# A change to a kernel

A Trainium2 kernel in raw Bass. Each change is traced through the code before it is run; then its result is given, and at the end why.

## The inputs

From the reference program:

~~~python
D_MODEL = 1024
BATCH = 1
SEQ = 256
DEPTH = 1
M_HEADS = 4
M_V_WIDTH = 2 * D_MODEL
M_QK_WIDTH = D_MODEL
M_DV = M_V_WIDTH // M_HEADS
M_DK = M_QK_WIDTH // M_HEADS
M_CHUNK = 128
CONV_K = 4
A_HEADS = D_MODEL // 128
A_DH = 64
A_QK_WIDTH = A_HEADS * 2 * A_DH
A_V_WIDTH = A_HEADS * 2 * A_DH
Q_BLOCK = 128
REL_BUCKETS = 32
REL_MAX_DIST = 128
EPS = 1e-6
SPLITS = (M_QK_WIDTH, M_QK_WIDTH, M_V_WIDTH, M_V_WIDTH, M_V_WIDTH, M_HEADS, M_HEADS,
          A_QK_WIDTH, A_QK_WIDTH, A_V_WIDTH, A_V_WIDTH, D_MODEL, D_MODEL)
N_IN = 3 * M_QK_WIDTH - M_QK_WIDTH + 3 * M_V_WIDTH + 2 * M_HEADS + 2 * A_QK_WIDTH + 2 * A_V_WIDTH + 2 * D_MODEL
GRID_W = 64
CTX_LEN = 256
CONV_WIDTH = D_MODEL // 2
RET_HEADS = 4
RET_HEAD_DIM = (D_MODEL - CONV_WIDTH) // RET_HEADS
RET_WIDTH = RET_HEADS * RET_HEAD_DIM
MIX_WIDTH = CONV_WIDTH + RET_WIDTH
RET_CHUNK = 128
ROPE_BASE = 10000.0
N_EXPERTS = 16
EC_CAPACITY_FACTOR = 2
D_EXPERT = 2 * D_MODEL
RMS_EPS = 1e-6
GN_EPS = 1e-6
def setup_inputs(seed=0):
    out = dict(first_inputs(seed))
    for name, value in second_inputs(seed + 1).items():
        if name != "x":
            out[name + "_2"] = value
    return out
def setup_inputs(seed=0):
    import zlib
    import numpy as np
    out = dict(_drawn_inputs(seed))
    spreads = {}
    factors = {'conv_b': 8.0,
     'lam_q1': 8.0,
     'lam_q2': 8.0,
     'anorm_g': 3.077,
     'post_ffn_g_2': 4.016,
     'conv_b_2': 3.101,
     'ret_norm_g_2': 2.87,
     'b_router_2': 8.0}
    for name, (base, spread) in spreads.items():
        noise = np.random.default_rng([zlib.crc32(name.encode()), seed]).standard_normal(out[name].shape)
        drawn = base * np.exp(spread * noise) if base else spread * noise
        out[name] = __import__('jax').numpy.asarray(drawn.astype(out[name].dtype))
    for name, factor in factors.items():
        out[name] = (out[name] * factor).astype(out[name].dtype)
    return out
~~~

## The kernel

This version passes the check below. Parts that the changes do not touch are left out, as marked.

~~~python
from contextlib import ExitStack
import math
import numpy as np
import concourse.bass as bass
from concourse import mybir
F32 = mybir.dt.float32
F32R = mybir.dt.float32r
ALU = mybir.AluOpType
ACT = mybir.ActivationFunctionType
AX = mybir.AxisListType.X
P = 128
T = 256
NT = T // P
D = 1024
KD = D // P
W = 512
MH, MDV, MDK = 4, 512, 256
AH, ADH = 8, 64
RH, RD = 4, 128
NBUCKET, MAXDIST = 32, 128
NE, CAP, DE = 16, 32, 2048
# ... lines 22 to 26 left out
SPLITS = (1024, 1024, 2048, 2048, 2048, MH, MH, 1024, 1024, 1024, 1024, 1024, 1024)
QM, KM, VM, OM, ZM, IM, FM, QA, KA, VA, ZA, GM, GA = (sum(SPLITS[:i]) for i in range(13))
CB2, CC2, CX2, Q2, K2, V2, G2 = (W * i for i in range(7))
ROWS, COLS, CONST, EARLY, LATE = {}, {}, {}, {}, {}
def _lay(table, *items):
    at = 0
    for name, n in items:
        table[name] = (at, n)
# ... lines 35 to 53 left out
    early = np.zeros((P, EARLY["all"][1]), np.float32)
# ... lines 55 to 84 left out
SLOTS = (
# ... lines 86 to 135 left out
    after = {}
# ... lines 137 to 144 left out
def _bank_uses():
# ... lines 146 to 148 left out
    for s, (name, *_) in enumerate(SLOTS):
        a, b = pair_of(s)
# ... lines 151 to 159 stand in the diff
        misc[6] += [f"ML1_{h}"]
# ... lines 161 to 171 stand in the diff
        misc[5].append(f"HF{2 * h + 1}")
# ... lines 173 to 199 left out
    for b in misc:
        uses[b] += misc[b]
# ... lines 202 to 207 stand in the diff
class Order:
# ... lines 209 to 218 left out
def build(nc, dram, out):
    ctx = ExitStack()
    with ctx:
        sems = {}
        def S(name):
            if name not in sems:
                sems[name] = ctx.enter_context(nc.semaphore(name))
            return sems[name]
        FULL = [S(f"full{b}") for b in range(8)]
        FREE = [S(f"free{b}") for b in range(8)]
        def full(name):
            return FULL[USE[name][0]], USE[name][1] + 1
        def free(name):
            return FREE[USE[name][0]], USE[name][1] + 1
        MEM_AT = 16512
        RING_AT, WS_AT, HT_AT, X_AT, ARENA_AT, KEEP_AT = 0, 32, 64, 80, 88, 200
# ... lines 235 to 244 left out
        def at(kb, *shape, dtype=F32):
            return buf(ARENA_AT + kb, *shape, dtype=dtype)
        kept = [0]
        def small(*shape, dtype=F32):
            n = int(np.prod(shape))
            v = buf(KEEP_AT + kept[0] / KB, *shape, dtype=dtype)
            kept[0] += (n + 7) // 8 * 8
            assert kept[0] <= 1998
            return v
        ps = ctx.enter_context(nc.psum_tensor("ps", [P, 8, W], F32))
# ... lines 255 to 258 left out
        HTH, HTL = buf(HT_AT, KD, T, dtype=F32R), buf(HT_AT + 8, KD, T, dtype=F32R)
        X = buf(X_AT, NT, D)
        const, cols = small(CONST["all"][1]), small(COLS["all"][1])
        wr = small(KD, NE)
        brt, table, lg, lgs, lt1, lt2 = small(NE), small(AH), small(2 * RH), small(2 * RH), small(2 * RH), small(2 * RH)
        cst, crep, crep2 = small(3 * KD), small(KD, 32), small(KD, 32)
        gate_pow, ones = small(16), small(2)
        SH, GS, SH2, GS2, SHC, GSC, ag = (small(KD) for _ in range(7))
# ... lines 267 to 269 left out
        hssq, assq, csq = small(NT * MH), small(NT * AH), small(NT)
        xsq, gmean, gsq = small(2, NT), small(NT * RH), small(NT * RH)
        wfb = small(2, NT, RH)
        msq, hsq, mrs, osq = small(NT, 2), small(NT), small(NT), small(NT)
# ... lines 274 to 280 stand in the diff
        def row(name):
            a, m = ROWS[name]
            return dram["rows"][a:a + m]
        ident, iota, causal = (part(const, CONST, n) for n in ("ident", "iota", "causal"))
        cw = part(cols, COLS, "conv_w").rearrange("p (j c) -> p j c", j=4)
# ... lines 286 to 291 stand in the diff
        HM = at(16, NT, 2 * D)
        ET, PT = at(32, MH, 3 * P), [at(38 + 1.5 * i, 3 * P) for i in range(2)]
        MODT = [at(43, W), at(45, W), at(47, W)]
        AJ = at(49, T)
# ... lines 296 to 302 stand in the diff
        TA = [at(102 + 2 * i, W) for i in range(3)]
        brow, lam4 = at(102, 2 * T)[0:AH, :], at(104, 4 * ADH)
        ABIAS, AGAIN = at(108, W), at(110, W)
        SGM, SGA = at(0, NT, D), at(8, NT, D)
# ... lines 307 to 313 stand in the diff
        late = at(32, LATE["all"][1])
        SC2R, GG2 = at(20, D), at(108, D)
# ... lines 316 to 319 left out
        KC, VC, KF = at(90, NT, W), at(94, NT, W), [at(98 + 4 * i, NT, W) for i in range(2)]
# ... lines 321 to 420 left out
        def _(e):
            opened = {b: 0 for b in range(8)}
            def begin(name):
                b, i = USE[name]
                assert opened[b] == i, (name, opened[b], i)
                opened[b] += 1
                if i:
                    e.wait_ge(FREE[b], i)
                return b
            def mm(o, lhsT, rhs, start, stop):
                return e.matmul(o, lhsT, rhs, start=start, stop=stop, skip_group_check=True)
            def flip(o, i):
                k = i.shape[0]
                return e.transpose(o, i, ident[0:k, 0:k])
# ... lines 435 to 440 left out
            def half(g, ts):
                s, kp, first, last, step = HALVES[g]
                name, kind, w, c0, of = SLOTS[s]
# ... lines 444 to 451 left out
                if kind == "N":
                    for t in ts:
# ... lines 454 to 459 left out
                        if last:
                            ins.then_inc(FULL[bank], 1)
                else:
                    for kk in range(2):
                        k = 2 * kp + kk
                        for j in range(4):
                            bank, js = pair_of(s)[j // 2], slice(j * P, (j + 1) * P)
# ... lines 467 to 470 left out
                            if last and kk == 1 and j % 2 == 1:
                                ins.then_inc(FULL[bank], 1)
                if not last and ts[-1] == NT - 1:
                    ins.then_inc(S("p_half"), 1)
            def ada(a):
                w, c0, groups, kt, q = ada_chunk(a)
# ... lines 477 to 481 left out
                e.wait_ge(S("v_crep"), 1)
                slot = ring_ada[kt - 1][LOAD_AT["ada", a] % RING]
                for kk in range(kt):
                    k = q * kt + kk
# ... lines 486 to 503 stand in the diff
                e.wait_ge(S("a_gf"), 1)
# ... lines 505 to 507 left out
                ins.then_inc(FULL[6], 1)
            def gate_rows(i):
# ... lines 510 to 513 left out
                ins.then_inc(FULL[b], 1)
            def bias_turn(j):
                b = begin(f"BT{j}")
                e.wait_ge(S("brev_in"), 16)
                mm(ps[:, b, :], part(early, EARLY, "mirror"), BREV[:, 2 * j:2 * j + 2, :].rearrange("p a b -> p (a b)"),
                   True, True).then_inc(FULL[b], 1)
# ... lines 520 to 554 left out
            def attn_flips(h):
                e.wait_ge(S("v_am"), h + 1)
                begin(f"FL{h}")
                for j in range(3):
                    ins = flip(ps[:, 6, j * P:(j + 1) * P], AM[h % 2][:, j * P:(j + 1) * P])
                ins.then_inc(FULL[6], 1)
# ... lines 561 to 570 left out
            def states(d):
                b = begin(f"ST{d}")
                e.wait_ge(S("v_kf"), d + 1)
                for name in ("CVa", "CVb"):
                    e.wait_ge(*free(name))
                for h in range(RH):
                    hs = slice(h * RD, (h + 1) * RD)
                    for t in range(NT):
                        ins = mm(ps[:, b, hs], KF[d][:, t, hs], VC[:, t, hs], t == 0, t == NT - 1)
                ins.then_inc(FULL[b], 1)
            def ret_scores(h):
# ... lines 582 to 587 left out
                ins.then_inc(FULL[b], 1)
            def ret_values(h):
# ... lines 590 to 597 left out
                for nt in range(NT):
# ... lines 599 to 603 left out
                    if h == RH - 1:
                        ins.then_inc(FULL[6 + nt], 1)
            e.wait_ge(S("const_in"), 16)
            e.wait_ge(S("v_xn"), NT)
# ... lines 608 to 619 stand in the diff
                if ts[-1] != NT - 1:
                    continue
# ... lines 622 to 649 stand in the diff
                    begin("R1F")
# ... lines 651 to 653 left out
                    ins.then_inc(FULL[6], 1)
# ... lines 655 to 667 left out
                if s in (31, 32) and c == 1:
                    n = s - 31
# ... lines 670 to 698 stand in the diff
                if (s, c) == (41, 0):
# ... lines 700 to 708 left out
            for t in range(NT):
                e.wait_ge(S("v_h2"), t + 1)
                for g in range(2):
# ... lines 712 to 714 left out
                    ins.then_inc(FULL[b], 1)
# ... lines 716 to 721 left out
                ins.then_inc(FULL[b], 1)
# ... lines 723 to 794 left out
        def _(e):
            order = Order(e, S("a_own"))
            def act(o, i, f, scale=1.0, bias=0.0, accum=None, to=None):
                if order.behind:
                    e.wait_ge(*order.behind)
                mark = order.mark(to)
                if accum is None:
                    e.activation(o, i, f, bias=bias, scale=scale).then_inc(mark[0], 1)
                else:
                    e.activation(o, i, f, bias=bias, scale=scale, accum_out=accum).then_inc(mark[0], 1)
                order.behind = mark
            def copy(o, i, to=None, scale=1.0):
                act(o, i, ACT.Copy, scale=scale, to=to)
# ... lines 808 to 815 left out
            def modulate_hi(name, dst, gs, sh):
                q, b = int(name[2]), USE[name][0]
                if q % 2 == 0:
                    e.wait_ge(*full(name))
                    for i in range(2):
                        k = 2 * q + i
                        act(HS[0][:, i * T:(i + 1) * T], ps[:, b, i * T:(i + 1) * T], ACT.Identity, scale=gs[:, k:k + 1],
                            bias=sh[:, k:k + 1], to=free(name) if i else None)
# ... lines 824 to 840 left out
            def columns(name, o, scale=1.0):
                for i in range(2):
# ... lines 843 to 856 stand in the diff
                two = dst[:, c0 % KD:c0 % KD + 4, :].rearrange("p a b -> p (a b)")
# ... lines 858 to 867 left out
            e.dma_start(cols, dram["cols"]).then_inc(S("cols_in"), 16)
            e.dma_start(const, dram["const"]).then_inc(S("const_in"), 16)
# ... lines 870 to 872 left out
            for t in range(NT):
                act(XJ[:, t, :], X[:, t, :], ACT.Square, accum=csq[:, t:t + 1], to=S("a_xsq"))
            e.wait_ge(S("v_ls1"), 1)
# ... lines 876 to 882 stand in the diff
            e.wait_ge(*free("R0"))
            for q in range(4):
                if q == 2:
                    e.wait_ge(S("v_mod"), 1)
                modulate_hi(f"XT{q}", HTH, GS, SH)
            hi(2)
            for g in range(NHALF):
                s, c = HALVES[g][4]
# ... lines 891 to 916 stand in the diff
                    columns(f"QA{(s - 9) // 2}", QAT[:, 2 * (s - 9):2 * (s - 9) + 4, :], scale=ADH ** -0.5)
# ... lines 918 to 920 left out
                    rows(f"VA{s - 13}", lambda t: VAN[:, t, (s - 13) * W:(s - 12) * W])
# ... lines 922 to 928 stand in the diff
                if 14 <= s < 22 and c == 1:
                    h = s - 14
                    e.wait_ge(*full(f"AV{h}"))
# ... lines 932 to 938 stand in the diff
                    for m in range(2):
# ... lines 940 to 944 left out
                if 19 <= s < 23 and c == 1:
                    n = s - 19
                    for t in range(NT):
# ... lines 948 to 955 stand in the diff
                if s in (27, 28) and c == 0:
# ... lines 957 to 961 left out
                if s in (27, 28) and c == 2:
# ... lines 963 to 972 stand in the diff
# ... lines 973 to 982 left out
                if (s, c) == (34, 2):
# ... lines 984 to 991 stand in the diff
                if (s, c) == (35, 0):
# ... lines 993 to 1000 stand in the diff
                    e.wait_ge(S("v_wt"), h + 1)
                    act(WT[:, h, :], WT[:, h, :], ACT.Exp)
                    act(XI[:, 0, h, :], part(late, LATE, "n1"), ACT.Exp, scale=lgs[:, h:h + 1])
# ... lines 1004 to 1027 stand in the diff
                if (s, c) == (40, 0):
# ... lines 1029 to 1042 left out
                if (s, c) == (43, 1):
                    for q in range(2):
                        e.wait_ge(*free("CB" + "ab"[q]))
# ... lines 1046 to 1090 left out
        def _(e):
            order = Order(e, S("v_own"))
            def tt(o, a, b, op, to=None):
                if order.behind:
                    e.wait_ge(*order.behind)
                mark = order.mark(to)
                e.tensor_tensor(o, a, b, op).then_inc(mark[0], 1)
                order.behind = mark
            def ts(o, a, s1, s2, op0, op1=None, to=None):
                if order.behind:
                    e.wait_ge(*order.behind)
                mark = order.mark(to)
                if op1 is None:
                    e.tensor_scalar(o, a, s1, None, op0).then_inc(mark[0], 1)
                else:
                    e.tensor_scalar(o, a, s1, s2, op0, op1).then_inc(mark[0], 1)
                order.behind = mark
            def stt(o, a, s, b, op0, op1, to=None):
                if order.behind:
                    e.wait_ge(*order.behind)
                mark = order.mark(to)
                e.scalar_tensor_tensor(out=o, in0=a, scalar=s, in1=b, op0=op0, op1=op1).then_inc(mark[0], 1)
                order.behind = mark
            def recip(o, a, to=None):
                if order.behind:
                    e.wait_ge(*order.behind)
                mark = order.mark(to)
                e.reciprocal(o, a).then_inc(mark[0], 1)
                order.behind = mark
            def copy(o, a, to=None):
                if order.behind:
                    e.wait_ge(*order.behind)
                mark = order.mark(to)
                e.tensor_copy(o, a).then_inc(mark[0], 1)
                order.behind = mark
# ... lines 1126 to 1163 left out
            def scaled_lo(name, dst, hi, k, g):
# ... lines 1165 to 1168 left out
                for i in range(2):
                    stt(dst[:, k + i, :], ps[:, b, i * T:(i + 1) * T], g[:, k + i:k + i + 1], hi[:, k + i, :].bitcast(F32),
# ... lines 1171 to 1184 stand in the diff
                stt(o, x, 0.0, o, ALU.min, ALU.subtract, to=to)
# ... lines 1186 to 1193 left out
            e.wait_ge(S("a_xsq"), NT)
            ts(csq, csq, 1.0 / D, EPS, ALU.mult, ALU.add, to=S("v_pow"))
# ... lines 1196 to 1210 stand in the diff
            neglam = lamv[:, 0:1]
            ts(neglam, neglam, LAM_INIT, None, ALU.subtract)
            e.wait_ge(S("a_wif"), 1)
            tt(WIF[1], wif, WIF[0].bitcast(F32), ALU.subtract, to=S("v_wif"))
# ... lines 1215 to 1223 stand in the diff
            modulate("XT3", GS, SH)
# ... lines 1225 to 1232 stand in the diff
                    e.wait_ge(S("a_conv"), 4 * ("Q0", "K0", "Q1", "K1").index(name) + j // 2 * 2 + 2)
                    for back in (1, 2, 3):
                        stt(o[:, back:T], v[:, 0:T - back], cw[:, 3 - back, c:c + 1], o[:, back:T], ALU.mult, ALU.add,
                            to=free(n) if back == 3 and j % 2 else None)
# ... lines 1237 to 1271 left out
            def attn_maps(h):
                L, am = LG[h % 2], AM[h % 2]
                e.wait_ge(S("a_exp"), h + 1)
                recip(sm, sm)
                ts(sm[:, 1, :], sm[:, 1, :], neglam, None, ALU.mult)
                for q, (a, b) in enumerate(((0, T), (T, T + P))):
                    ts(L[:, 1, a:b], L[:, 1, a:b], sm[:, 1, q:q + 1], None, ALU.mult)
                    stt(am[:, a:b], L[:, 0, a:b], sm[:, 0, q:q + 1], L[:, 1, a:b], ALU.mult, ALU.add, to=S("v_am") if q else None)
            def rotary(x, cn, sn, i):
# ... lines 1281 to 1295 left out
            wn = part(late, LATE, "wn").rearrange("p (a t) -> p a t", a=2)
# ... lines 1297 to 1322 stand in the diff
                if (s, c) == (6, 1):
                    e.wait_ge(*full("GF"))
# ... lines 1325 to 1351 left out
                if (s, c) == (21, 3):
                    e.wait_ge(*full("R1F"))
                    v = ps[:, 6, :].rearrange("p (b n j) -> p n b j", b=4, n=4)
                    for pick, sh, gs in ((0, SH2, GS2), (16, SHC, GSC)):
# ... lines 1356 to 1359 left out
                        stt(gs, gs, 1.0, part(cols, COLS, "pre_mix_g"), ALU.add, ALU.mult,
# ... lines 1361 to 1374 stand in the diff
                    n = s - 19
                    for t in range(NT):
                        u = 2 * n + t
                        e.wait_ge(*free(f"O{n}" + "ab"[t]))
                        hm = HM[:, t, n * W:(n + 1) * W]
                        tt(hm, hm, TA[u % 3], ALU.mult, to=S("v_og"))
                if (s, c) == (22, 2):
                    e.wait_ge(S("a_hssq"), 2 * MH)
                    ts(hssq, hssq, 1.0 / MDV, EPS, ALU.mult, ALU.add, to=S("v_pow"))
                if 23 <= s < 27 and c == 0:
# ... lines 1385 to 1387 left out
                    for t in range(NT):
                        u = 8 + 2 * n + t
                        e.wait_ge(*free(f"Z{n}" + "ab"[t]))
                        hm = HM[:, t, n * W:(n + 1) * W]
                        stt(hm, hm, hssq[:, NT * n + t:NT * n + t + 1], TA[u % 3], ALU.mult, ALU.mult, to=S("v_z"))
                if s in (27, 28) and c == 0:
                    n = s - 27
                    for t in range(NT):
                        u = 16 + 2 * n + t
                        e.wait_ge(*free(f"ZA{n}" + "ab"[t]))
# ... lines 1398 to 1449 left out
                if (s, c) == (35, 0):
# ... lines 1451 to 1460 stand in the diff
                if s == 30 and c or (s, c) == (31, 0):
                    q = c - 1 if s == 30 else 3
# ... lines 1463 to 1491 stand in the diff
                               to=S("v_wfb") if d and t else None)
                if s == 38 and c:
# ... lines 1494 to 1515 stand in the diff
                    tt(RP[h % 2], ps[:, 4 + h % 2, :].rearrange("p (a b) -> p a b", a=NT),
# ... lines 1517 to 1655 left out
        def _(e):
            done = [0]
            def power(n, v):
                e.wait_ge(S("v_pow"), n)
                if done[0]:
                    e.wait_ge(S("g_own"), done[0])
                e.tensor_tensor(v, v, gate_pow[:, 0:v.shape[1]], ALU.pow).then_inc(S("g_pow"), 1)
            def load(o, i, name):
                e.dma_start(o, i).then_inc(S(name), 16)
            e.memset(gate_pow, -0.5).then_inc(S("g_own"), 1)
            e.memset(ones, 1.0).then_inc(S("g_own"), 1)
# ... lines 1667 to 1673 stand in the diff
            load(wr, dram["w_router"].rearrange("(k p) n -> p k n", p=P), "router_in")
            load(brt, row("b_router").partition_broadcast(P), "router_in")
            toep = dram["toeplitz"]
            e.wait_ge(*free("BROW"))
# ... lines 1678 to 1682 left out
            def rows_out(tile, groups, at_):
                for n in range(groups):
                    e.dma_start(dram["mods"][at_ + n * W:at_ + (n + 1) * W].unsqueeze(0), tile[32 * n:32 * n + 1, :]).then_inc(S("mods"), 16)
# ... lines 1686 to 1689 left out
            e.wait_ge(*full(f"ML1_{MH - 1}"))
            load(late, dram["late"], "late_in")
            e.wait_ge(*full(f"FL{AH - 1}"))
# ... lines 1693 to 1695 left out
            load(AGAIN, dram["ada_gain"][:, W:2 * W], "again_in")
            rows_out(MODT[2], 4, D)
            power(2, assq)
            power(3, hssq)
            e.wait_ge(S("v_modt"), 2)
            rows_out(MODT[0], 4, 3 * D)
            power(4, csq)
            e.wait_ge(*full("PA1b"))
            e.wait_ge(S("mods"), 160)
            for i, (o, name) in enumerate(((GATE, "gate_in"), (G1, "mix_in"), (SH2R, "mix_in"))):
                load(o, dram["mods"][i * D:(i + 1) * D].partition_broadcast(P), name)
# ... lines 1707 to 1726 left out
def arrange(inputs):
# ... lines 1728 to 1740 left out
    cols = np.zeros((P, COLS["all"][1]), np.float32)
# ... lines 1742 to 1764 left out
def program(nc, arrays):
    dram = {n: nc.dram_tensor(f"in_{n}", v.shape, F32, kind="ExternalInput").ap() for n, v in arrays.items()}
    dram["toeplitz"] = nc.dram_tensor("toeplitz", (AH * 2 * T,), F32, kind="Internal").ap()
    dram["mods"] = nc.dram_tensor("mods", (5 * D,), F32, kind="Internal").ap()
# ... lines 1769 to 1778 left out
~~~

## The check

Each version is built for the chip and then run in the instruction-level simulator with its race detector on. The run must end, and the outputs must be finite and agree with the reference within bounds. A version can fail by a data race, a semaphore race, a deadlock, NaN or inf, wrong values, a read of memory that it has not written, or a refusal by the build. The simulator fills memory that was never written with NaN and refuses most reads of bytes that still belong to an earlier tile.

## Change 1, to the kernel above

~~~diff
--- before.py
+++ after.py
@@ -151,9 +151,9 @@
         uses[a].append(name + "a")
         uses[b].append(name + "b")
     misc = {4: [], 5: [], 6: [], 7: ["R0", "R1", "R2", "R3", "R4"]}
-    misc[6] += ["BROW", "GATE", "GF"]
+    misc[6] += ["R0F", "GATE", "GF"]
     misc[4] += ["NM0", "BT0", "BT2"]
-    misc[5] += ["NM1", "BT1", "BT3"]
+    misc[5] += ["BROW", "NM1", "BT1", "BT3"]
     for h in range(MH):
         misc[4] += [f"SC{h}", f"DN{h}"]
         misc[5] += [f"ML0_{h}"]
@@ -161,11 +161,8 @@
     for h in range(AH):
         misc[4].append(f"AS0_{h}")
         misc[5].append(f"AS1_{h}")
-    for h in range(AH + 1):
-        if h < AH:
-            misc[6].append(f"FL{h}")
-        if h:
-            misc[6].append(f"AV{h - 1}")
+    for h in range(AH):
+        misc[6] += [f"FL{h}", f"AV{h}"]
     misc[6].append("R1F")
     for h in range(MH):
         misc[4].append(f"HF{2 * h}")
@@ -202,6 +199,7 @@
     return uses
 BANK_USES = _bank_uses()
 USE = {name: (b, i) for b, names in BANK_USES.items() for i, name in enumerate(names)}
+WT_STEPS = ((34, 3), (36, 3), (37, 0), (38, 0))
 NCH = 12
 E_SLOTS = 9
 E_ORDER = (66, "HT", 82, "ring2", "ring0", "WS0", "WS2", 50, 16)
@@ -274,7 +272,6 @@
         aff, rmax = small(NT, NE), small(NT)
         ONE = small(NT, CAP)
         own, over, same, rank = small(NT), small(NT), small(NT), small(NT)
-        WIF = [small(KD, 2 * MH, dtype=F32R) for _ in range(2)]
         def part(v, table_, name, rows=P):
             s, n = table_[name]
             return v[0:rows, s:s + n]
@@ -286,6 +283,7 @@
         cb, mg = part(cols, COLS, "conv_b"), part(cols, COLS, "mnorm_g")
         w2, b2 = part(cols, COLS, "conv_w_2").rearrange("p (j c) -> p j c", j=3), part(cols, COLS, "conv_b_2")
         ADA0 = [at(8 * k, 2048) for k in range(KD)]
+        MOD0 = at(82, W)
         XN, XJ = at(66, NT, D), at(74, NT, D)
         HS = [at(108 + 2 * i, W) for i in range(2)]
         QT, KT = at(0, KD, T), at(8, KD, T)
@@ -296,7 +294,7 @@
         QAT, KAT, VAN, BIAS = at(50, AH, T), at(58, AH, T), at(66, NT, D), at(74, AH, T)
         BREV, HA = at(82, AH, T), at(82, NT, D)
         early = at(90, EARLY["all"][1])
-        wif = at(96.5, KD, 2 * MH)
+        wif, WIF = at(96.5, KD, 36), [at(105 + 1.25 * i, KD, 36, dtype=F32R) for i in range(2)]
         gi, gf, gF, gt1, gt2 = (at(97 + i, T)[0:MH, :] for i in range(5))
         LG = [at(90 + 3 * i, 2, 3 * P) for i in range(2)]
         AM, AT = [at(96 + 1.5 * i, 3 * P) for i in range(2)], [at(99 + 1.5 * i, 3 * P) for i in range(2)]
@@ -307,7 +305,7 @@
         HMH, HML = at(50, 2 * KD, T, dtype=F32R), at(66, 2 * KD, T, dtype=F32R)
         HAH, HAL = at(16, KD, T, dtype=F32R), at(24, KD, T, dtype=F32R)
         YTH, YTL = at(50, KD, T, dtype=F32R), at(58, KD, T, dtype=F32R)
-        CXN, CJ = at(90, NT, D), at(82, NT, D)
+        CXN, CJ = at(90, NT, D), at(98, D)
         CTH, CTL = at(66, KD, T, dtype=F32R), at(74, KD, T, dtype=F32R)
         GATE, FG, G1, SH2R = at(16, D), at(20, D), at(24, D), at(28, D)
         XJ2, X2N = at(8, NT, D), at(0, NT, D)
@@ -486,18 +484,15 @@
                     for n_ in range(groups):
                         ins = mm(ps[32 * n_:32 * n_ + 32, 7, :], rep[:, k, :], slot[:, kk, n_ * W:(n_ + 1) * W], k == 0, k == KD - 1)
                 ins.then_inc(FULL[7] if a in ADA_LAST else S("p_ada"), 1)
-            def gates(j):
-                if j == 0:
-                    begin("GATE")
-                    e.wait_ge(S("v_wif"), 1)
-                js = slice(j * MH, (j + 1) * MH)
-                o = ps[0:MH, 6, j * T:(j + 1) * T]
+            def gates():
+                begin("GATE")
+                e.wait_ge(S("v_wif"), 1)
+                o = ps[0:36, 6, 0:T]
                 for k in range(KD):
-                    mm(o, WIF[0][:, k, js], HTH[:, k, :], j == 0 and k == 0, False)
-                    mm(o, WIF[0][:, k, js], HTL[:, k, :], False, False)
-                    ins = mm(o, WIF[1][:, k, js], HTH[:, k, :], False, k == KD - 1)
-                if j == 1:
-                    ins.then_inc(FULL[6], 1)
+                    mm(o, WIF[0][:, k, :], HTH[:, k, :], k == 0, False)
+                    mm(o, WIF[0][:, k, :], HTL[:, k, :], False, False)
+                    ins = mm(o, WIF[1][:, k, :], HTH[:, k, :], False, k == KD - 1)
+                ins.then_inc(FULL[6], 1)
             def gate_flips():
                 begin("GF")
                 e.wait_ge(S("v_gf"), 1)
@@ -608,12 +603,17 @@
             for q in range(4):
                 flip_pair(f"XT{q}", XN, 2 * q)
             begin("R0")
-            e.wait_ge(S("v_cst"), 1)
+            e.wait_ge(S("v_crep"), 1)
             for k in range(KD):
                 e.wait_ge(S(f"ada0_{k}"), 16)
-                for i in range(16):
-                    ins = mm(ps[:, 7, i:i + 1], ADA0[k][:, i * P:(i + 1) * P], cst[:, k:k + 1], k == 0 and i == 0, k == KD - 1)
+                for n in range(4):
+                    ins = mm(ps[32 * n:32 * n + 32, 7, :], crep[:, k, :], ADA0[k][:, n * W:(n + 1) * W], k == 0, k == KD - 1)
             ins.then_inc(FULL[7], 1)
+            begin("R0F")
+            e.wait_ge(*free("R0"))
+            for b in range(4):
+                ins = flip(ps[:, 6, b * P:(b + 1) * P], MOD0[:, b * P:(b + 1) * P])
+            ins.then_inc(FULL[6], 1)
             for g, ts in UNITS:
                 half(g, ts)
                 s, c = HALVES[g][4]
@@ -622,28 +622,28 @@
                 if (s, c) == (0, 0):
                     begin("BROW")
                     e.wait_ge(S("bias_in"), 32)
-                    mm(ps[0:AH, 6, :], table[0:NBUCKET, :], part(early, EARLY, "onehot", NBUCKET), True, True).then_inc(FULL[6], 1)
-                if s == 1 and c in (1, 2):
-                    gates(c - 1)
+                    mm(ps[0:AH, 5, :], table[0:NBUCKET, :], part(early, EARLY, "onehot", NBUCKET), True, True).then_inc(FULL[5], 1)
+                if (s, c) == (1, 1):
+                    gates()
                 if (s, c) == (6, 0):
                     gate_flips()
                 if (s, c) == (6, 1):
                     gate_rows(0)
                     gate_rows(1)
-                if (s, c) == (7, 1):
+                if (s, c) == (7, 0):
                     bias_turn(0)
                     bias_turn(1)
-                if (s, c) == (7, 3):
+                if (s, c) == (7, 2):
                     bias_turn(2)
                     bias_turn(3)
                 if 8 <= s < 12 and c == 0:
                     mlstm_scores(s - 8)
                 if 8 <= s < 12 and c == 2:
                     mlstm_values(s - 8)
-                if 13 <= s < 21 and c == 0:
-                    attn_flips(s - 13)
                 if 14 <= s < 22 and c == 0:
                     attn_values(s - 14)
+                if 13 <= s < 21 and c == 1:
+                    attn_flips(s - 13)
                 if 12 <= s < 20 and c == 1:
                     attn_scores(s - 12)
                 if (s, c) == (21, 2):
@@ -670,29 +670,28 @@
                     e.wait_ge(S("v_y"), 2 * n + 2)
                     flip_pair(f"YF{2 * n}", SGM, 4 * n)
                     flip_pair(f"YF{2 * n + 1}", SGM, 4 * n + 2)
-                if (s, c) == (35, 0):
+                if (s, c) == (35, 2):
                     e.wait_ge(S("v_x2n"), NT)
                     for q in range(4):
                         flip_pair(f"XF{q}", X2N, 2 * q)
-                if (s, c) == (38, 1):
+                if (s, c) == (38, 0):
                     e.wait_ge(S("v_rot"), 4)
                     flip_pair("QF0", QX, 0)
                     flip_pair("QF1", QX, 2)
-                if (s, c) == (39, 0):
+                if (s, c) == (39, 1):
                     e.wait_ge(S("v_rot"), 6)
                     flip_pair("KF0", KX, 0)
                     flip_pair("KF1", KX, 2)
-                if s == 39 and c in (1, 2):
-                    states(c - 1)
-                if (s, c) == (39, 2):
+                if s == 39 and c in (2, 3):
+                    states(c - 2)
+                if (s, c) == (39, 3):
                     ret_scores(0)
-                if (s, c) == (39, 3):
+                if (s, c) == (40, 0):
                     ret_scores(1)
-                if (s, c) == (40, 0):
+                if (s, c) == (40, 1):
                     ret_values(0)
-                if (s, c) == (40, 1):
+                if (s, c) == (40, 2):
                     ret_scores(2)
-                if (s, c) == (40, 2):
                     ret_values(1)
                 if (s, c) == (40, 3):
                     ret_scores(3)
@@ -843,14 +842,13 @@
                     n = name + "ab"[i]
                     e.wait_ge(*full(n))
                     copy(o[:, 2 * i:2 * i + 2, :].rearrange("p a b -> p (a b)"), ps[:, USE[n][0], :], to=free(n), scale=scale)
-            def conv(name, dst, c0):
-                for i in range(2):
-                    n = name + "ab"[i]
-                    e.wait_ge(*full(n))
-                    for j in range(2):
-                        c = c0 + 2 * i + j
-                        act(dst[:, c % KD, :], ps[:, USE[n][0], j * T:(j + 1) * T], ACT.Identity, scale=cw[:, 3, c:c + 1],
-                            bias=cb[:, c:c + 1], to=S("a_conv"))
+            def conv(name, dst, c0, i):
+                n = name + "ab"[i]
+                e.wait_ge(*full(n))
+                for j in range(2):
+                    c = c0 + 2 * i + j
+                    act(dst[:, c % KD, :], ps[:, USE[n][0], j * T:(j + 1) * T], ACT.Identity, scale=cw[:, 3, c:c + 1],
+                        bias=cb[:, c:c + 1], to=S("a_conv"))
             def conv_silu(name, dst, c0):
                 for i in range(2):
                     e.wait_ge(*free(name + "ab"[i]))
@@ -876,7 +874,7 @@
             act(lt1, lt1, ACT.Exp, scale=-1.0, to=S("a_ls1"))
             e.wait_ge(S("v_lam"), 1)
             act(lamv, lamv, ACT.Exp, to=S("a_lam"))
-            e.wait_ge(S("few_in"), 48)
+            e.wait_ge(S("few_in"), 64)
             copy(WIF[0], wif, to=S("a_wif"))
             for g in range(2):
                 hi(g)
@@ -891,26 +889,26 @@
                 hi(g + AHEAD)
                 if s in (1, 3, 5, 7):
                     name, dst, c0 = {1: ("Q0", QT, 0), 3: ("K0", KT, 8), 5: ("Q1", QT, 4), 7: ("K1", KT, 12)}[s]
-                    if c == 0:
-                        conv(name, dst, c0)
-                    if c == 2:
+                    if c < 2:
+                        conv(name, dst, c0, c)
+                    if c == 3:
                         conv_silu(name, dst, c0)
                 if s in (2, 4, 6, 8) and c == 0:
                     n = s // 2 - 1
                     rows(f"V{n}", lambda t: HM[:, t, n * W:(n + 1) * W])
-                if (s, c) == (2, 2):
+                if (s, c) == (2, 1):
                     e.wait_ge(S("v_gabs"), 1)
                     act(gt1, gt1, ACT.Exp, scale=-1.0, to=S("a_gabs"))
-                if (s, c) == (4, 2):
+                if (s, c) == (5, 0):
                     e.wait_ge(S("v_gm"), 1)
                     act(gf, gf, ACT.Exp, scale=-1.0, to=S("a_gf"))
-                if (s, c) in ((6, 3), (7, 1)):
+                if (s, c) in ((6, 3), (7, 0)):
                     for h in (0, 1) if s == 6 else (2, 3):
                         e.wait_ge(*free(f"NM{h // 2}"))
                         act(ET[:, h, 0:2 * P], ET[:, h, 0:2 * P], ACT.Exp, bias=ccol[:, 0, h:h + 1])
                         act(ET[:, h, 2 * P:3 * P], ET[:, h, 2 * P:3 * P], ACT.Exp, bias=ccol[:, 1, h:h + 1], to=S("a_et"))
-                if (s, c) in ((7, 3), (8, 1)):
-                    for j in (0, 1) if s == 7 else (2, 3):
+                if (s, c) in ((7, 1), (7, 3)):
+                    for j in (0, 1) if c == 1 else (2, 3):
                         e.wait_ge(*full(f"BT{j}"))
                         copy(BIAS[:, 2 * j:2 * j + 2, :].rearrange("p a b -> p (a b)"), ps[:, 4 + j % 2, :], to=free(f"BT{j}"))
                 if s in (9, 11) and c == 0:
@@ -922,7 +920,7 @@
                 if 15 <= s < 19 and c == 0:
                     n = (s - 15) % 2
                     rows(f"G{'MA'[(s - 15) // 2]}{n}", lambda t: (SGM, SGA)[(s - 15) // 2][:, t, n * W:(n + 1) * W])
-                if 13 <= s < 21 and c == 1:
+                if 13 <= s < 21 and c == 2:
                     h = s - 13
                     e.wait_ge(*full(f"FL{h}"))
                     copy(AT[h % 2], ps[:, 6, 0:3 * P], to=free(f"FL{h}"))
@@ -932,7 +930,7 @@
                     copy(HA[:, :, h * P:(h + 1) * P], ps[:, 6, 0:T].rearrange("p (t e) -> p t e", t=NT))
                     act(AJ[:, 0:P], ps[:, 6, 0:P], ACT.Square, accum=assq[:, h:h + 1])
                     act(AJ[:, P:T], ps[:, 6, P:T], ACT.Square, accum=assq[:, AH + h:AH + h + 1], to=free(f"AV{h}"))
-                if 12 <= s < 20 and c == 2:
+                if 12 <= s < 20 and c == 3:
                     h = s - 12
                     L = LG[h % 2]
                     e.wait_ge(S("v_mx"), h + 1)
@@ -948,8 +946,8 @@
                         u = 2 * n + t
                         e.wait_ge(S("v_og"), u + 1)
                         act(TA[u % 3], HM[:, t, n * W:(n + 1) * W], ACT.Square, accum=hssq[:, u:u + 1], to=S("a_hssq"))
-                if s in (20, 21) and c in (2, 3):
-                    dst = (SGM, SGA)[s - 20][:, c - 2, :]
+                if s in (21, 22) and c in (2, 3):
+                    dst = (SGM, SGA)[s - 21][:, c - 2, :]
                     act(dst, dst, ACT.Sigmoid, to=S("a_gate"))
                 if 23 <= s < 27 and c == 0:
                     gated(f"Z{s - 23}", 8 + 2 * (s - 23), ACT.Silu)
@@ -963,10 +961,10 @@
                     n = s - 27
                     for i in range(2):
                         scaled_hi(f"AF{2 * n + i}", HAH, 4 * n + 2 * i, ag)
-                if (s, c) == (29, 1):
+                if (s, c) == (24, 3):
                     e.wait_ge(S("cx_in"), 16)
                     for t in range(NT):
-                        act(CJ[:, t, :], CXN[:, t, :], ACT.Square, accum=csq[:, t:t + 1], to=S("a_xsq"))
+                        act(CJ, CXN[:, t, :], ACT.Square, accum=csq[:, t:t + 1], to=S("a_xsq"))
                 if s == 30 and c or (s, c) == (31, 0):
                     q = c - 1 if s == 30 else 3
                     if q == 2:
@@ -984,8 +982,8 @@
                     for t in range(NT):
                         e.wait_ge(S("v_x"), NT + t + 1)
                         act(XJ2[:, t, :], X[:, t, :], ACT.Square, accum=xsq[:, 1, t:t + 1], to=S("a_x"))
-                if s == 35 and c:
-                    for q in ((0, 1), (2,), (3,))[c - 1]:
+                if (s, c) in ((35, 3), (36, 0), (36, 1)):
+                    for q in (0, 1) if s == 35 else (2 + c,):
                         if q == 2:
                             e.wait_ge(S("v_mod"), 9)
                         modulate_hi(f"XF{q}", HTH, GS2, SH2)
@@ -993,8 +991,8 @@
                     rows("CK", lambda t: KC[:, t, :])
                 if (s, c) == (36, 0):
                     rows("CV", lambda t: VC[:, t, :])
-                if s == 36 and c in (1, 2, 3) or (s, c) == (37, 2):
-                    h = c - 1 if s == 36 else 3
+                if (s, c) in WT_STEPS:
+                    h = WT_STEPS.index((s, c))
                     if h == 0:
                         e.wait_ge(S("late_in"), 16)
                         e.wait_ge(S("v_ls"), 1)
@@ -1004,24 +1002,24 @@
                     act(XI[:, 1, h, :], part(late, LATE, "n2"), ACT.Exp, scale=lgs[:, RH + h:RH + h + 1], to=S("a_xi"))
                 if (s, c) == (37, 0):
                     rows("Q2", lambda t: QX[:, t, :])
-                if (s, c) == (37, 3):
+                if (s, c) == (38, 1):
                     e.wait_ge(S("v_wfb"), 1)
                     act(wfb, wfb, ACT.Exp, to=S("a_wfb"))
                 if (s, c) == (38, 0):
                     rows("K2", lambda t: KX[:, t, :])
-                if (s, c) == (38, 2):
+                if (s, c) == (38, 1):
                     for q in range(2):
                         e.wait_ge(*full(f"QF{q}"))
                         copy(QXT[:, 2 * q:2 * q + 2, :].rearrange("p a b -> p (a b)"), ps[:, 4 + q, :], to=free(f"QF{q}"))
                 if (s, c) == (39, 0):
                     rows("V2b", lambda t: VX[:, t, :])
-                if (s, c) == (39, 1):
+                if (s, c) == (39, 2):
                     for q in range(2):
                         e.wait_ge(*full(f"KF{q}"))
                         copy(KXT[:, 2 * q:2 * q + 2, :].rearrange("p a b -> p (a b)"), ps[:, 4 + q, :], to=free(f"KF{q}"),
                              scale=RD ** -0.5)
-                if (s, c) in ((39, 2), (39, 3)):
-                    d = c - 2
+                if (s, c) in ((39, 3), (40, 0)):
+                    d = 0 if s == 39 else 1
                     e.wait_ge(S("mods"), 160)
                     e.wait_ge(*full(f"ST{d}"))
                     copy(SF[:, d, :], ps[:, 6 + d, :], to=free(f"ST{d}"))
@@ -1171,14 +1169,18 @@
                         ALU.mult, ALU.subtract, to=free(name) if i else None)
             def logs_first(x, t1, to):
                 stt(t1, x, -1.0, x, ALU.mult, ALU.max, to=to)
-            def logs_rest(o, x, t1, t2):
-                ts(t2, t1, 2.0, None, ALU.add)
-                recip(t2, t2)
-                tt(t1, t1, t2, ALU.mult)
-                tt(t2, t1, t1, ALU.mult)
-                ts(o, t2, 1.0 / 15, None, ALU.mult)
-                for n in (13, 11, 9, 7, 5, 3):
-                    stt(o, o, 1.0 / n, t2, ALU.add, ALU.mult)
+            def logs_rest(o, x, t1, t2, i):
+                if i == 0:
+                    ts(t2, t1, 2.0, None, ALU.add)
+                    recip(t2, t2)
+                if i == 1:
+                    tt(t1, t1, t2, ALU.mult)
+                    tt(t2, t1, t1, ALU.mult)
+                    ts(o, t2, 1.0 / 15, None, ALU.mult)
+                    stt(o, o, 1.0 / 13, t2, ALU.add, ALU.mult)
+                if i == 2:
+                    for n in (11, 9, 7, 5, 3):
+                        stt(o, o, 1.0 / n, t2, ALU.add, ALU.mult)
             def logs_last(o, x, t1, to=None):
                 stt(o, o, 1.0, t1, ALU.add, ALU.mult)
                 ts(o, o, 2.0, None, ALU.mult)
@@ -1196,15 +1198,16 @@
             e.wait_ge(S("g_pow"), 1)
             for t in range(NT):
                 ts(XN[:, t, :], X[:, t, :], csq[:, t:t + 1], None, ALU.mult, to=S("v_xn"))
-            e.wait_ge(S("few_in"), 48)
+            e.wait_ge(S("few_in"), 64)
             logs_first(lg, lt1, S("v_ls1"))
-            e.wait_ge(S("few_in"), 48)
+            e.wait_ge(S("few_in"), 64)
             l4 = lam4.rearrange("p (a b) -> p a b", a=4)
             tt(l4[:, 0:4:2, :], l4[:, 0:4:2, :], l4[:, 1:4:2, :], ALU.mult)
             reduce(lamv, l4[:, 0:4:2, :], ALU.add, to=S("v_lam"))
             ts(ag, part(cols, COLS, "anorm_g"), 1.0 - LAM_INIT, None, ALU.mult)
             e.wait_ge(S("a_ls1"), 1)
-            logs_rest(lgs, lg, lt1, lt2)
+            for i in range(3):
+                logs_rest(lgs, lg, lt1, lt2, i)
             logs_last(lgs, lg, lt1, to=S("v_ls"))
             e.wait_ge(S("a_lam"), 1)
             tt(lamv[:, 0:1], lamv[:, 1:2], lamv[:, 0:1], ALU.subtract)
@@ -1215,9 +1218,13 @@
             for g in range(2):
                 lo(g)
             e.wait_ge(*full("R0"))
-            tt(GS, ps[:, 7, 8:16], part(cols, COLS, "b_sc"), ALU.add)
+            copy(MOD0, ps[:, 7, :], to=free("R0"))
+            e.wait_ge(*full("R0F"))
+            v = ps[:, 6, :].rearrange("p (b n j) -> p n b j", b=4, n=4)
+            tt(GS.rearrange("p (n b) -> p n b", n=2), v[:, 2:4, :, 0], part(cols, COLS, "b_sc").rearrange("p (n b) -> p n b", n=2), ALU.add)
             stt(GS, GS, 1.0, part(cols, COLS, "norm_g"), ALU.add, ALU.mult)
-            tt(SH, ps[:, 7, 0:8], part(cols, COLS, "b_sh"), ALU.add, to=free("R0"))
+            tt(SH.rearrange("p (n b) -> p n b", n=2), v[:, 0:2, :, 0], part(cols, COLS, "b_sh").rearrange("p (n b) -> p n b", n=2), ALU.add,
+               to=free("R0F"))
             modulate("XT1", GS, SH)
             modulate_lo("XT0", 1, HTL, HTH)
             modulate_lo("XT1", 1, HTL, HTH)
@@ -1225,8 +1232,8 @@
             modulate_lo("XT2", 1, HTL, HTH)
             modulate_lo("XT3", 1, HTL, HTH)
             lo(2)
-            def conv(name, dst, c0):
-                for j in range(4):
+            def conv(name, dst, c0, i):
+                for j in ((0, 1), (2,), (3,))[i]:
                     n = name + "ab"[j // 2]
                     c = c0 + j
                     o, v = dst[:, c % KD, :], ps[:, USE[n][0], (j % 2) * T:(j % 2 + 1) * T]
@@ -1297,26 +1304,32 @@
             for g in range(NHALF):
                 s, c = HALVES[g][4]
                 lo(g + AHEAD)
-                if s in (1, 3, 5, 7) and c == 0:
-                    conv(*{1: ("Q0", QT, 0), 3: ("K0", KT, 8), 5: ("Q1", QT, 4), 7: ("K1", KT, 12)}[s])
-                if (s, c) == (1, 2):
+                if s in (1, 3, 5, 7) and c < 3:
+                    conv(*{1: ("Q0", QT, 0), 3: ("K0", KT, 8), 5: ("Q1", QT, 4), 7: ("K1", KT, 12)}[s], c)
+                if (s, c) == (2, 1):
                     e.wait_ge(*full("BROW"))
-                    tt(brow, ps[0:AH, 6, :], part(early, EARLY, "future", AH), ALU.add, to=free("BROW"))
+                    tt(brow, ps[0:AH, 5, :], part(early, EARLY, "future", AH), ALU.add, to=free("BROW"))
                 if (s, c) == (2, 0):
                     e.wait_ge(*full("GATE"))
                     b_if = part(cols, COLS, "b_if", MH)
                     ts(gi, ps[0:MH, 6, 0:T], b_if[:, 0:1], None, ALU.add)
-                    ts(gf, ps[0:MH, 6, T:2 * T], b_if[:, 1:2], None, ALU.add, to=free("GATE"))
+                    copy(gf, ps[32:32 + MH, 6, 0:T], to=free("GATE"))
+                    ts(gf, gf, b_if[:, 1:2], None, ALU.add)
                     logs_first(gf, gt1, S("v_gabs"))
+                if (s, c) == (2, 2):
+                    e.wait_ge(S("a_gabs"), 1)
+                    logs_rest(gF, gf, gt1, gt2, 0)
                 if (s, c) == (2, 3):
-                    e.wait_ge(S("a_gabs"), 1)
-                    logs_rest(gF, gf, gt1, gt2)
+                    logs_rest(gF, gf, gt1, gt2, 1)
                 if (s, c) == (4, 0):
+                    logs_rest(gF, gf, gt1, gt2, 2)
+                if (s, c) == (4, 1):
                     logs_last(gF, gf, gt1)
                     ts(gt1, gt1, 0.0, None, ALU.mult)
+                if (s, c) == (4, 2):
                     scan(gf, gF, gt1, ALU.add)
                     tt(gi, gi, gf, ALU.subtract)
-                if (s, c) == (4, 1):
+                if (s, c) == (4, 3):
                     scan(gF, gi, gt1, ALU.max)
                     tt(gf, gf, gF, ALU.add, to=S("v_gm"))
                     ts(gF, gF, -1.0, None, ALU.mult, to=S("v_gf"))
@@ -1361,14 +1374,14 @@
                             to=None if pick == 0 else free("R1F"))
                 if 12 <= s < 20 and c == 2:
                     attn_logits(s - 12)
-                if 12 <= s < 20 and c == 3:
-                    attn_maps(s - 12)
+                if 13 <= s < 21 and c == 0:
+                    attn_maps(s - 13)
                 if (s, c) == (22, 0):
                     e.wait_ge(*free(f"AV{AH - 1}"))
                     ts(assq, assq, 1.0 / (2 * ADH), EPS, ALU.mult, ALU.add, to=S("v_pow"))
-                if s == 24 and c in (2, 3):
+                if s in (23, 24) and c == 3:
                     e.wait_ge(S("g_pow"), 2)
-                    t = c - 2
+                    t = s - 23
                     ha = HA[:, t, :].rearrange("p (h e) -> p h e", h=AH)
                     tt(ha, ha, assq[:, t * AH:(t + 1) * AH].unsqueeze(2).broadcast_to([P, AH, 2 * ADH]), ALU.mult)
                 if 19 <= s < 23 and c == 0:
@@ -1451,10 +1464,10 @@
                     e.wait_ge(S("g_pow"), 6)
                     for t in range(NT):
                         ts(X2N[:, t, :], X[:, t, :], xsq[:, 1, t:t + 1], None, ALU.mult, to=S("v_x2n"))
-                if (s, c) == (29, 3):
+                if (s, c) == (25, 1):
                     e.wait_ge(S("a_xsq"), 2 * NT)
                     ts(csq, csq, 1.0 / D, EPS, ALU.mult, ALU.add, to=S("v_pow"))
-                if (s, c) == (30, 0):
+                if (s, c) == (26, 3):
                     e.wait_ge(S("g_pow"), 4)
                     for t in range(NT):
                         ts(CXN[:, t, :], CXN[:, t, :], csq[:, t:t + 1], None, ALU.mult, to=S("v_cx"))
@@ -1463,29 +1476,29 @@
                     if q % 2:
                         modulate(f"CF{q}", GSC, SHC)
                     modulate_lo(f"CF{q}", 5, CTL, CTH)
-                if (s, c) == (35, 1):
+                if (s, c) == (35, 3):
                     modulate("XF1", GS2, SH2)
-                if s == 35 and c:
-                    for q in ((0, 1), (2,), (3,))[c - 1]:
+                if (s, c) in ((35, 3), (36, 0), (36, 1)):
+                    for q in (0, 1) if s == 35 else (2 + c,):
                         if q == 3:
                             modulate("XF3", GS2, SH2)
                         modulate_lo(f"XF{q}", 9, HTL, HTH)
-                if s == 36 and c in (1, 2, 3) or (s, c) == (37, 2):
-                    h = c - 1 if s == 36 else 3
+                if (s, c) in WT_STEPS:
+                    h = WT_STEPS.index((s, c))
                     if h == 0:
                         e.wait_ge(S("late_in"), 16)
                     ts(WT[:, h, :], part(late, LATE, "ahead"), lgs[:, h:h + 1], None, ALU.mult)
                     stt(WT[:, h, :], part(late, LATE, "behind"), lgs[:, RH + h:RH + h + 1], WT[:, h, :], ALU.mult, ALU.add,
                         to=S("v_wt"))
-                if s == 36 and c:
+                if (s, c) in ((35, 1), (35, 2), (36, 2)):
                     for n in ("CKa", "CKb"):
                         e.wait_ge(*free(n))
-                    rotary(KC, "cosc", "sinc", c - 1)
+                    rotary(KC, "cosc", "sinc", ((35, 1), (35, 2), (36, 2)).index((s, c)))
                 if s == 37 and c:
                     for n in ("Q2a", "Q2b"):
                         e.wait_ge(*free(n))
                     rotary(QX, "cosx", "sinx", c - 1)
-                if (s, c) == (37, 3):
+                if (s, c) == (37, 0):
                     for d in range(2):
                         for t in range(NT):
                             ts(wfb[:, d, t, :], lgs[:, d * RH:(d + 1) * RH], wn[:, d, t:t + 1], None, ALU.mult,
@@ -1494,22 +1507,22 @@
                     for n in ("K2a", "K2b"):
                         e.wait_ge(*free(n))
                     rotary(KX, "cosx", "sinx", c - 1)
-                if (s, c) in ((38, 0), (39, 0)):
-                    d = s - 38
+                if (s, c) in ((39, 0), (39, 1)):
+                    d = c
                     if d == 0:
                         e.wait_ge(S("a_wfb"), 1)
                         ts(wfb, wfb, RD ** -0.5, None, ALU.mult)
                     tt(KF[d].rearrange("p t (h e) -> p t h e", h=RH), KC.rearrange("p t (h e) -> p t h e", h=RH),
                        wfb[:, d, :, :].unsqueeze(3).broadcast_to([P, NT, RH, RD]), ALU.mult, to=S("v_kf"))
-                if s == 39 and c in (1, 2):
-                    d = c - 1
+                if s == 39 and c in (2, 3):
+                    d = c - 2
                     if d == 0:
                         e.wait_ge(S("a_xi"), RH)
                         for n in ("QF0", "QF1"):
                             e.wait_ge(*free(n))
                     tt(QS[:, d, :].rearrange("p (h t) -> p h t", h=RH), QXT, XI[:, d, :, :], ALU.mult, to=S("v_qs"))
-                if (s, c) in ((39, 3), (40, 0), (40, 2), (41, 0)):
-                    h = ((39, 3), (40, 0), (40, 2), (41, 0)).index((s, c))
+                if (s, c) in ((40, 0), (40, 1), (40, 3), (41, 0)):
+                    h = ((40, 0), (40, 1), (40, 3), (41, 0)).index((s, c))
                     e.wait_ge(*full(f"RS{h}"))
                     for d in range(2):
                         e.wait_ge(*free(f"ST{d}"))
@@ -1667,7 +1680,10 @@
             done[0] = 2
             load(lg, row("decay").partition_broadcast(P), "few_in")
             load(lam4, row("lam").partition_broadcast(P), "few_in")
-            load(wif, dram["w_in"][:, IM:IM + 2 * MH].rearrange("(k p) n -> p k n", p=P), "few_in")
+            e.memset(wif, 0.0).then_inc(S("g_wif"), 1)
+            e.wait_ge(S("g_wif"), 1)
+            for j in range(2):
+                load(wif[:, :, 32 * j:32 * j + MH], dram["w_in"][:, IM + j * MH:IM + (j + 1) * MH].rearrange("(k p) n -> p k n", p=P), "few_in")
             power(1, csq)
             load(early, dram["early"], "bias_in")
             load(table[0:NBUCKET, :], dram["rel_bias"], "bias_in")
~~~

### Trace

1. Hunks in order:
- Bank table: bank 6 gains R0F, BROW moves to bank 5, the FL/AV order is rewritten.
- WT_STEPS is added.
- WIF leaves `small`. MOD0 appears at 82. wif grows to 36 columns at 96.5, WIF sits at 105 and 106.25, and CJ becomes one row tile at 98.
- PE: one `gates()` into ps[0:36, 6]; R0 becomes row matmuls into bank 7 plus an R0F flip into bank 6; BROW uses bank 5; bias, attention and retention steps shift.
- ACT: `conv` takes a half index, few_in becomes 64, many (s, c) steps move.
- DVE: `logs_rest` is split, the R0 consumer is rewritten, `conv` is split, the `gf` gate read comes from partition 32, many steps move.
- Pool: memset of wif with g_wif, and two loads instead of one.

2. Bank 6 order. The table gives R0F, GATE, GF, FL0, AV0, FL1, AV1 and so on to FL7, AV7, R1F. PE issues R0F before the units, `gates()` at (1,1), GF at (6,0), FL0 at (13,1), AV0 at (14,0), FL1 at (14,1), then FL7 at (20,1), AV7 at (21,0), R1F at (21,2). In the middle, step 17 runs AV3 at c 0 and FL4 at c 1. The assert on `opened` is met for these printed uses. BROW is the first misc use of bank 5 and is opened at (0,0), ahead of NM1 and BT1.

3. Is the wif load complete and ordered? Pool runs `e.memset(wif, 0.0).then_inc(S("g_wif"), 1)` and `e.wait_ge(S("g_wif"), 1)` before the two loads, so the DMA follows the zeros. few_in receives lg, lam4 and two wif loads: 4 × 16 = 64, which both ACT and DVE await. The total is the only value waited for, so the partial increments of the DMAs cannot satisfy it early.

4. Space. wif is 8 × 36 × 4 = 1152 bytes, 96.5 to 97.625 KiB, so it now overlaps gi at 97 to 98. gi is written at (2,0) after full GATE; PE reached GATE only after v_wif, which DVE raised after the last read of wif. That closes it. WIF occupies 105 to 106.125 and 106.25 to 107.375; lam4 ends at 105 and HS starts at 108. TA reaches there, but its printed uses begin around step 19, long after GATE.

5. Gate operands. Columns 0..3 and 32..35 of the stationary operand give partitions 0..3 and 32..35; the rest are zeros. One start matmul clears quadrants 0 and 1. `copy(gf, ps[32:32 + MH, 6, 0:T])` has a single PSUM input at a quadrant start, and the bias add then runs at partition 0. The copy releases GATE after the gi read, through the `Order` chain.

6. R0 arithmetic. Row group n puts modulation value n·512 + j on partitions 32n..32n+31 of bank 7. The four groups lie in four quadrants, so each k == 0 start clears only its own bits. MOD0 takes all 128 partitions; flip b gives v[p, n, b, 0] = value n·512 + b·128 + p, i.e. chunk 4n + b. n = 0, 1 feed SH and n = 2, 3 feed GS, the same chunks as columns 0:8 and 8:16 before. The values are right. The producer of v_crep is left out.

7. Who is told that GS and SH are ready? Before the change the last DVE instruction was `tt(SH, ps[:, 7, 0:8], ..., to=free("R0"))`, so free R0 meant both were written. Now the DVE order is:
- `copy(MOD0, ps[:, 7, :], to=free("R0"))`
- `e.wait_ge(*full("R0F"))`
- `tt(GS..., v[:, 2:4, :, 0], ...)`, `stt(GS, ...)`, `tt(SH..., to=free("R0F"))`

R0F is produced on PE only after `e.wait_ge(*free("R0"))`. So free R0 necessarily precedes every write of GS and SH.

8. Does ACT still wait on free R0? The ACT hunk ends with `hi(g)`; the next printed kernel line is `e.wait_ge(*free("R0"))`, outside every hunk and so unchanged. Then q = 0 calls `modulate_hi("XT0", HTH, GS, SH)`. That takes the q % 2 == 0 branch, waits full XT0, and issues an activation with `scale=gs[:, k:k + 1], bias=sh[:, k:k + 1]`, k = 0. PE did the XT flips before R0, so full XT0 says nothing about GS. No printed ACT wait names FREE[6] or R0F here. The v_mod wait comes only at q == 2, after both q = 0 activations.

9. Timing of that read. When FREE[7] reaches 1, ACT may start at once, while DVE still needs four PE transposes and a full R0F. The activation's read of GS and SH columns 0 and 1 is unordered with the DVE writes, and will very likely precede them. The engines run in parallel and are ordered only by semaphores, as the Trainium skill's architecture overview says. The read would also take NaN fill, since nothing printed writes GS earlier.

10. Remaining places, briefly. MOD0 at 82 lies under BREV; Pool waits for free BROW, which follows DVE's BROW read, PE's BROW matmul and hence the flips, so it is safe. `conv` halves: a_conv thresholds 4i + 2 and 4i + 4 match two ACT increments per half. ACT waits for v_gm at (5,0), and DVE raises it at (4,3). CJ at 98 to 102 overlaps AT, which AV7 read; ACT awaited full AV7 before (24,3). power(4) sits behind v_modt 2 on Pool, whose producer is left out, so the (26,3) wait for g_pow 4 stays undetermined.

11. Weighing. The certain fault is at the start: the free R0 increment moved ahead of the GS and SH writes while ACT's wait stayed on it. No semaphore orders ACT's scale and bias read against DVE's writes on any schedule. With the race detector on, this should be reported as a data race; NaN from unwritten GS or SH is the runner-up symptom of the same fault. Forecast: data race on GS/SH.

Verdict before the run: it fails with a data race (chance of passing: 4 in 100).

### Result

The version read memory that it had not written, or went out of bounds.

~~~text
RuntimeError: Attempt to read data for sbuf tensor b38_86 (id: 43) accessed memory that's uninitialized
~~~

## Trying a fix

Steps 7 to 9 found it. The message's SBUF tensor b38_86 (id 43) is likely GS or SH, read as XT0's scale or bias; its naming is in left-out lines. ACT must wait on R0F, whose release follows both writes. No other printed wait shares the slip.

~~~diff
--- before.py
+++ after.py
@@ -879,5 +879,5 @@
             for g in range(2):
                 hi(g)
-            e.wait_ge(*free("R0"))
+            e.wait_ge(*free("R0F"))
             for q in range(4):
                 if q == 2:
~~~

`free("R0F")` is raised by the final SH write, which follows both GS writes in DVE order, so ACT reads finished columns. R0F is the first use of bank 6, so the count is 1. PE needs only DVE's copy to issue the flips, so no cycle with ACT arises. What remains is a hidden second fault: the order of Pool's `power(4, csq)` behind `v_modt` and the moved steps rest partly on left-out lines. Chance of passing: 82 in 100.

The patched version deadlocked.

~~~text
DeadlockException: Deadlock detected!
simulate(): machine quiescent with 5 timeline(s) still parked — deadlock:
  Core 0: DVE waits for PL, PL waits for DVE.
  Core 0: DVE is stuck at I-10129 (EventSemaphore, just before kernel.py:1102): g_pow (Sem231) is 3 and must be >= 4. PL I-11385 (TensorTensor, kernel.py:1675) would add 1, but comes 5 instructions after I-11379, where PL is stuck; 9 more instructions would add to it.
  Core 0: PL is stuck at I-11379 (DMACopy, kernel.py:1701): v_modt (Sem234) is 1 and must be >= 2. DVE I-10230 (TensorTensor, kernel.py:1095) would add 1, but comes 61 instructions after I-10129, where DVE is stuck.
  Core 0: ACT is stuck at I-8266 (EventSemaphore, just before kernel.py:801): full4 (Sem104) is 24 and must be >= 25. PE I-3441 (Matmult, kernel.py:432) would add 1, but comes 4 instructions after I-3437, where PE is stuck; 12 more instructions would add to it.
[cut]
~~~

### A second try, on top of the first

The first fault is gone: ACT now reads finished GS and SH, and the run goes much further. A deadlock that the first failure hid now shows. DVE waits at `kernel.py:1102` for `g_pow` 4 and has 3; in change 1 that is the CXN scaling, moved from (30, 0) to (26, 3). Pool would add the missing count in `power(4, csq)`, but is stuck before it at `kernel.py:1701`, with `v_modt` 1 where 2 is needed. DVE raises that count 61 instructions after its own wait, so each engine waits for the other. ACT's line is not in the named cycle; the rest is cut. Either the move to (26, 3) must be undone, or `power(4, csq)` must precede the `v_modt` wait. The second keeps the change.

~~~diff
--- before.py
+++ after.py
@@ -1714,7 +1714,7 @@
             power(2, assq)
             power(3, hssq)
+            power(4, csq)
             e.wait_ge(S("v_modt"), 2)
             rows_out(MODT[0], 4, 3 * D)
-            power(4, csq)
             e.wait_ge(*full("PA1b"))
             e.wait_ge(S("mods"), 160)
~~~

`power(4, csq)` now needs only `v_pow` 4, which DVE raises at (25, 1), before its wait at (26, 3). Powers still run in the order 2, 3, 4, so the `v_pow` and `g_pow` counts keep their meaning. DVE then goes on to raise `v_modt` to 2, and Pool stores `MODT[0]`. The message names one cycle only, but its tail is cut, and later moved steps that no run has reached may hold another fault. Chance of passing: 80 in 100.

The patched version passed the check.

The pass confirms both hunks together; it does not test the second alone, and the patched version was not run on a chip. That b38_86 is GS or SH stays a guess at left-out lines. The patch cures both faults and keeps every moved step. "Either the move to (26, 3) must be undone" is too narrow: to break this cycle the scaling could also stand anywhere on DVE between the raise of `v_modt` to 2 and (30, 0). The first try's "R0F is the first use of bank 6, so the count is 1" rests on left-out lines of the bank table; `free("R0F")` takes its count from `USE` in any case.

## Why change 1 failed

The rule that decides the first failure is the checker's refusal of a read of memory never written, as the check and the message state it. Before the change, DVE's last write of the pair was `tt(SH, ps[:, 7, 0:8], ..., to=free("R0"))`, after GS in the same `Order` chain, so ACT's one wait covered both.

The second fault has its own rule: an engine runs its instructions in order, so a wait cannot be met by an increment that stands behind a wait on the waiting engine's own later work. Before the change the scaling stood at (30, 0). That version passed, so the second `v_modt` increment came earlier on DVE than this wait, and Pool could reach its power.

A chip could be harmed by the first fault too: the Trainium skill's architecture overview says engines synchronise only through semaphores, so ACT could modulate with stale values.

The trace in hindsight. Steps 7 to 9 reach the real cause of the first failure; step 11 gives it the wrong kind. It says "With the race detector on, this should be reported as a data race; NaN from unwritten GS or SH is the runner-up symptom".

Step 9 had already written that the read "will very likely precede" the writes and that "nothing printed writes GS earlier". Together these mean that the first touch of those bytes is likely the read. The text of the check lists "a read of memory that it has not written" as a failure of its own. The trace treated it as NaN turning up later, and assumed without checking that the race would be reported first.

Step 10 came upon the second fault and left it open: "the (26,3) wait for g_pow 4 stays undetermined". The producer of `v_modt` is left out, so the printed lines could not settle it, but step 11 no longer weighs it. Step 2 leaves `ML1_0` to `ML1_3` out of bank 6, though the printed line `misc[6] += [f"ML1_{h}"]` puts them between GF and FL0; neither failure rests on this.

To carry over. When a release increment moves to an earlier instruction of a split step, check every wait on that semaphore for the data it used to cover. If the consumer can then run ahead of the first write of a buffer, the check may report an unwritten read instead of a race. When a wait moves earlier on one engine, check that its producer does not itself wait for something the same engine does later.
